# A change to a kernel

A Trainium2 kernel in Tile. Each change is traced through the code before it is run; then its result is given, and at the end why.

## The inputs

From the reference program:

~~~python
D_MODEL = 1024
BATCH = 1
SEQ = 1024
DEPTH = 1
N_ATTN_HEADS = 4
ATTN_HEAD_DIM = 64
ATTN_V_DIM = 2 * ATTN_HEAD_DIM
ATTN_QK_WIDTH = N_ATTN_HEADS * 2 * ATTN_HEAD_DIM
ATTN_WIDTH = N_ATTN_HEADS * ATTN_V_DIM
ROPE_THETA = 10000.0
Q_BLOCK = 128
CONV_WIDTH = 512
CONV_SIZE = 3
PEER_HEADS = 8
PEER_N_KEYS = 128
PEER_N_EXPERTS = PEER_N_KEYS * PEER_N_KEYS
PEER_HALF_DIM = 128
PEER_TOPK = 16
TOKEN_CHUNK = 128
NORM_EPS = 1e-6
IN_SIZES = (ATTN_QK_WIDTH, ATTN_QK_WIDTH, ATTN_WIDTH, CONV_WIDTH, CONV_WIDTH, CONV_WIDTH, D_MODEL, D_MODEL)
IN_WIDTH = 2 * ATTN_QK_WIDTH + ATTN_WIDTH + 3 * CONV_WIDTH + 2 * D_MODEL
kernel_name = "hybrid_diffattn_shortconv_peer_block"
_drawn_inputs = setup_inputs
def setup_inputs(seed: int = 0) -> dict:
    key = jax.random.key(seed)
    ks = jax.random.split(key, 20)
    f32 = jnp.float32
    n = lambda k, shape, sc: jax.random.normal(k, shape, f32) * sc
    return {
        "x": n(ks[0], (BATCH, SEQ, D_MODEL), 1.0),
        "attn_norm_w": 1.0 + n(ks[1], (DEPTH, D_MODEL), 0.01),
        "w_in": n(ks[2], (DEPTH, D_MODEL, IN_WIDTH), D_MODEL ** -0.5),
        "lambda_q1": n(ks[3], (DEPTH, ATTN_HEAD_DIM), 0.1),
        "lambda_k1": n(ks[4], (DEPTH, ATTN_HEAD_DIM), 0.1),
        "lambda_q2": n(ks[5], (DEPTH, ATTN_HEAD_DIM), 0.1),
        "lambda_k2": n(ks[6], (DEPTH, ATTN_HEAD_DIM), 0.1),
        "subln_w": 1.0 + n(ks[7], (DEPTH, ATTN_V_DIM), 0.01),
        "conv_w": n(ks[8], (DEPTH, CONV_SIZE, CONV_WIDTH), CONV_SIZE ** -0.5),
        "w_proj_attn": n(ks[9], (DEPTH, ATTN_WIDTH, D_MODEL), ATTN_WIDTH ** -0.5),
        "w_proj_conv": n(ks[10], (DEPTH, CONV_WIDTH, D_MODEL), CONV_WIDTH ** -0.5),
        "w_out": n(ks[11], (DEPTH, D_MODEL, D_MODEL), D_MODEL ** -0.5),
        "ffn_norm_w": 1.0 + n(ks[12], (DEPTH, D_MODEL), 0.01),
        "w_query": n(ks[13], (DEPTH, D_MODEL, PEER_HEADS * 2 * PEER_HALF_DIM), D_MODEL ** -0.5),
        "sub_keys": n(ks[14], (DEPTH, PEER_HEADS, 2, PEER_N_KEYS, PEER_HALF_DIM), PEER_HALF_DIM ** -0.5),
        "expert_u": n(ks[15], (DEPTH, PEER_N_EXPERTS, D_MODEL), D_MODEL ** -0.5),
        "expert_v": n(ks[16], (DEPTH, PEER_N_EXPERTS, D_MODEL), PEER_HEADS ** -0.5),
        "final_norm_w": 1.0 + n(ks[17], (D_MODEL,), 0.01),
    }
def setup_inputs(seed=0):
    import zlib
    import numpy as np
    out = dict(_drawn_inputs(seed))
    spreads = {}
    factors = {'attn_norm_w': 2.833,
     'lambda_q1': 12.741,
     'lambda_q2': 64.0,
     'subln_w': 40.488,
     'ffn_norm_w': 28.192,
     'final_norm_w': 33.034,
     'lambda_k1': 3.14}
    for name, (base, spread) in spreads.items():
        noise = np.random.default_rng([zlib.crc32(name.encode()), seed]).standard_normal(out[name].shape)
        drawn = base * np.exp(spread * noise) if base else spread * noise
        out[name] = __import__('jax').numpy.asarray(drawn.astype(out[name].dtype))
    for name, factor in factors.items():
        out[name] = (out[name] * factor).astype(out[name].dtype)
    return out
~~~

## The kernel

This version passes the check below. Parts that the changes do not touch are left out, as marked.

~~~python
from contextlib import ExitStack
import numpy as np
import concourse.bass as bass
import concourse.tile as tile
from concourse import mybir
from concourse._compat import with_exitstack
from concourse.masks import make_identity
F32 = mybir.dt.float32
BF16 = mybir.dt.bfloat16
F32R = mybir.dt.float32r
I32 = mybir.dt.int32
U32 = mybir.dt.uint32
AF = mybir.ActivationFunctionType
ALU = mybir.AluOpType
AX = mybir.AxisListType
PSUM = bass.MemoryType.PSUM
P = 128
S = 1024
D = 1024
NT = S // P
KD = D // P
GROUPS = ((0, 2), (2, 4), (6, 2))
DENSE = 1
GB = GROUPS[DENSE][1] * P
NB = GROUPS[DENSE][1]
B0 = GROUPS[DENSE][0]
ATILES = [t for g, (t0, n) in enumerate(GROUPS) if g != DENSE for t in range(t0, t0 + n)]
NH = 4
DH = 64
HM = 2 * NH
CW = 512
CT = CW // P
PH = 8
NK = 128
TOPK = 16
EPS = 1e-6
LAMBDA_INIT = 0.2
NEG = -3.0e38
KB = 2
NE = PH * TOPK
UVT = 5
# ... lines 42 to 50 stand in the diff
POOL_EVERY = (2, 2, 4, 4)
W_HOW = "pava"
TLS = True
ATT = ((8, 2), (6, 2), (4, 1))
@with_exitstack
def block_kernel(ctx, tc, x, wqkv, wcols, wpr, wo, wq, skT, uv, uT, an_w, fn_w, fin_w, sub_w,
                 conv_w, lq1, lk1, lq2, lk2, cosT, sinT, out):
    nc = tc.nc
    V, A, PL, PE, SP = nc.vector, nc.scalar, nc.gpsimd, nc.tensor, nc.sync
    left, right = ExitStack(), ExitStack()
    ctx.callback(left.close)
    ctx.callback(right.close)
    def pool(name, bufs=1, stack=None, **kw):
        return (stack or left).enter_context(tc.tile_pool(name=name, bufs=bufs, **kw))
    def rpool(name, bufs=1, stack=None):
        return (stack or right).enter_context(tc.tile_pool(name=name, bufs=bufs, side="right"))
    def pspool(name, bufs, stack):
        return pool(name, bufs, stack, space=PSUM)
    const = pool("const")
    tiny = pool("tiny", 4)
    idxp = pool("idxp", len(ATILES))
    dram = pool("dram", space=bass.MemoryType.DRAM)
    h_d = dram.tile([S, D], F32, name="h_d")
    hn_d = dram.tile([S, D], F32, name="hn_d")
    sc_d = dram.tile([S, 2 * PH * NK], F32, name="sc_d")
    xT_d = dram.tile([P, KD, S], F32, name="xT_d")
    kT_d = dram.tile([NH, P, 2, S], F32, name="kT_d")
    v_d = dram.tile([NH, P, NT, P], F32, name="v_d")
    hnT_d = dram.tile([P, KD, GB], F32, name="hnT_d")
# ... lines 80 to 84 left out
    iota = const.tile([P, NK], F32, name="iota")
    PL.iota(iota, pattern=[[1, NK]], base=0, channel_multiplier=0, allow_small_or_imprecise_dtypes=True)
    nlam = const.tile([P, 1], F32, name="nlam")
    def rows_bcast(pl, src, n, name):
        t = pl.tile([P, n], F32, name=name)
        SP.dma_start(out=t, in_=bass.AP(tensor=src.tensor, offset=src.offset, ap=[[0, P], [1, n]]))
        return t
    with ExitStack() as st:
# ... lines 93 to 96 left out
        for i in range(2):
            V.scalar_tensor_tensor(ltmp, lv[2 * i], 1.0, lv[2 * i + 1], op0=ALU.mult, op1=ALU.mult,
                                   accum_out=lsum[:, i:i + 1])
# ... lines 100 to 103 left out
    pro = ExitStack()
# ... lines 105 to 107 left out
    SP.dma_start(out=subw, in_=sub_w)
    V.tensor_scalar(subw, subw, 0.5 * (1.0 - LAMBDA_INIT), None, op0=ALU.mult)
    cw_t = pcon.tile([P, CT, 3], F32, name="cw_t")
    SP.dma_start(out=cw_t, in_=conv_w)
    cos_t = pcon.tile([P, NT, DH], F32, name="cos_t")
    SP.dma_start(out=cos_t, in_=cosT.rearrange("(n p) d -> p n d", p=P))
    sin_t = pcon.tile([P, NT, DH], F32, name="sin_t")
    SP.dma_start(out=sin_t, in_=sinT.rearrange("(n p) d -> p n d", p=P))
    halo = pcon.tile([P, len(GROUPS), KD, 2], F32, name="halo")
    zedge = pcon.tile([P, CT, 1], F32, name="zedge")
    ps = {}
    gens = []
    def start(gen, us):
        gens.append([gen, us, us])
        return gens[-1]
    def tick(us):
        for g in list(gens):
            g[1] -= us
            while g in gens and g[1] <= 0:
                g[1] += g[2]
                if next(g[0], "end") == "end":
                    gens.remove(g)
    def drain(g):
        if g in gens:
            gens.remove(g)
            for _ in g[0]:
                pass
# ... lines 135 to 140 left out
    def norm_rows(src, w_b, dst, junk, tag):
        ss = tiny.tile([P, 1], F32, name=f"ss_{tag}", tag=f"ss_{tag}")
        A.activation(junk, src, AF.Square, accum_out=ss)
        r = rstd_of(ss, D, 1, tag)
        V.scalar_tensor_tensor(dst, src, r, w_b, op0=ALU.mult, op1=ALU.mult)
    def four_transposes(dst, srcs):
        pt = ps['g'].tile([P, 4, P], F32, name="pt", tag="g")
        for k, s in enumerate(srcs):
            PE.transpose(out=pt[:, k, :], in_=s, identity=ident)
        A.copy(out=dst, in_=pt)
        tick(0.25)
    def transposes(src, dst, t0):
        for k0 in range(0, KD, 4):
            four_transposes(dst[:, k0:k0 + 4, t0:t0 + P],
                            [src[:, (k0 + k) * P:(k0 + k + 1) * P] for k in range(4)])
    def unit(wp, src, c):
        t = wp.tile([P, 2048], F32, name="w", tag="w")
        SP.dma_start(out=t, in_=src)
        return t.rearrange("p (k c) -> p k c", c=c)
    def units_k(wp, src, n):
        u = [unit(wp, src[n, i], 512) for i in range(2)]
        return [u[k // 4][:, k % 4, :] for k in range(KD)]
    def gemm(pd, lhs, rhs, us=0.853):
        n = len(lhs)
        for i in range(n):
            PE.matmul(pd, lhsT=lhs[i], rhs=rhs[i], start=i == 0, stop=i == n - 1)
        tick(us * n)
    def kts(t, sl):
        return [t[:, k, sl] for k in range(t.shape[1])]
    def row(wk, name):
        return wk.tile([P, D], F32, name=name, tag="row")
    def half(wk, name, n=512):
        return wk.tile([P, n], F32, name=name, tag="half")
    def rope(wk, pq, c, s):
        n = DH // 2
        pv = pq.rearrange("p (h d) -> p h d", d=DH)
        a, b = (half(wk, f"rope_{i}", pq.shape[1]) for i in "ab")
        av, bv = (t.rearrange("p (h d) -> p h d", d=DH) for t in (a, b))
        if len(c.shape) == 4:
            pv, av, bv = (t.rearrange("p (i m) d -> p i m d", m=2) for t in (pv, av, bv))
        V.tensor_tensor(out=av, in0=pv, in1=c, op=ALU.mult)
        V.tensor_tensor(out=bv[..., :n], in0=pv[..., n:], in1=s[..., :n], op=ALU.mult)
        V.tensor_tensor(out=bv[..., n:], in0=pv[..., :n], in1=s[..., n:], op=ALU.mult)
        V.tensor_add(a, a, b)
        return a.rearrange("p (h d) -> p h d", d=DH)
    def hm_transposes(st, dst):
        for h0 in range(0, st.shape[1], 4):
            four_transposes(dst[:, h0:h0 + 4, :],
                            [st[:, h0 + k].rearrange("p a d -> p (a d)") for k in range(4)])
    def stacked(wk, name, n=HM):
        t = wk.tile([P, D], F32R, name=name, tag="row")[:, :n * 2 * DH]
        return t.rearrange("p (h a d) -> p h a d", a=2, d=DH)
    def keys_values(xA):
        with ExitStack() as st:
            ps["g"] = pspool("ps_kv", 8, st)
# ... lines 196 to 294 stand in the diff
            wk = pool("convw", 5, stack=st)
            for ct in range(CT):
                if ct % 2 == 0:
                    wb, wc, wx = (unit(wring, wcols[2 * j + ct // 2], 256) for j in range(3))
                cs = slice((ct % 2) * P, (ct % 2 + 1) * P)
                z = wk.tile([P, n + 2], F32, name="z", tag="z", bufs=2)
                pc = ps['g'].tile([P, n], F32, name="pc", tag="g")
                gemm(pc, kts(wc, cs), allk)
                c = half(wk, "c", n)
                A.copy(out=c, in_=pc)
                px = ps['g'].tile([P, n], F32, name="px", tag="g")
                gemm(px, kts(wx, cs), allk)
                V.tensor_mul(z[:, 1:n + 1], px, c)
                if g == 0:
                    V.memset(z[:, 0:1], 0.0)
                else:
                    V.tensor_copy(out=z[:, 0:1], in_=zedge[:, ct, :])
                if g < len(GROUPS) - 1:
                    ph = ps['g'].tile([P, 4], F32, name="ph", tag="g")
                    for j, w in enumerate((wc, wx)):
                        gemm(ph[:, 2 * j:2 * j + 2], kts(w, cs), kts(halo[:, g], slice(0, 2)), 0.1)
                    hh = tiny.tile([P, 4], F32, name="hh", tag="hh")
                    V.tensor_copy(out=hh, in_=ph)
# ... lines 318 to 321 left out
                y = half(wk, "y", n)
                V.tensor_scalar(y, z[:, 0:n], cw_t[:, ct, 0:1], None, op0=ALU.mult)
                V.scalar_tensor_tensor(y, z[:, 1:n + 1], cw_t[:, ct, 1:2], y, op0=ALU.mult, op1=ALU.add)
                V.scalar_tensor_tensor(y, z[:, 2:n + 2], cw_t[:, ct, 2:3], y, op0=ALU.mult, op1=ALU.add)
                pb = ps['g'].tile([P, n], F32, name="pb", tag="g")
                gemm(pb, kts(wb, cs), allk)
                V.scalar_tensor_tensor(uTc[:, ct, :], pb, 0.5, y, op0=ALU.mult, op1=ALU.mult)
    def merge(n, wring, xT, j, src, mT):
        allk = kts(xT, slice(0, n))
        with ExitStack() as st:
            wk = pool("mrgw", 3, stack=st)
            for dt in range(KD):
                if dt % 4 == 0:
                    wp = unit(wring, wpr[j, dt // 4], 512)
                if dt % 2 == 0:
                    wg = unit(wring, wcols[6 + 4 * j + dt // 2], 256)
                pg = ps['g'].tile([P, n], F32, name="pg", tag="g")
                gemm(pg, kts(wg, slice((dt % 2) * P, (dt % 2 + 1) * P)), allk)
                sg = half(wk, "sg", n)
                A.activation(sg, pg, AF.Tanh, scale=0.5)
                py = ps['g'].tile([P, n], F32, name="py", tag="g")
                gemm(py, kts(wp, slice((dt % 4) * P, (dt % 4 + 1) * P)), kts(src, slice(0, n)))
                dst = mT[:, dt, :] if j == 1 else sg
                V.scalar_tensor_tensor(dst, sg, 1.0, py, op0=ALU.add, op1=ALU.mult)
                if j == 0:
                    PL.tensor_add(mT[:, dt, :], mT[:, dt, :], sg)
    def mix(t0, nt, keep_hn, wring, mT, hnT):
        with ExitStack() as st:
            wk = pool("mixw", 6, stack=st)
            fn_b = rows_bcast(pool("mixn", stack=st), fn_w, D, "fn_b")
            xts = []
            for i in range(nt):
# ... lines 354 to 364 stand in the diff
                        SP.dma_start(out=h_d[tt * P:(tt + 1) * P, :], in_=xt)
                        hn = row(wk, "hn")
# ... lines 367 to 397 stand in the diff
        V.max_index(out=i16[:, 0:8], in_max=v16[:, 0:8], in_values=vals)
        V.match_replace(out=tmp, in_to_replace=v16[:, 0:8], in_values=vals, imm_value=NEG)
        V.max(out=v16[:, 8:16], in_=tmp)
        V.max_index(out=i16[:, 8:16], in_max=v16[:, 8:16], in_values=tmp)
    def select_gen(small, tt, ev, gw):
        hh = PH // 2
        sh = [P, hh, TOPK, TOPK]
        s3 = [P, hh, TOPK]
        t = small
        for a in range(2):
            sc = t([P, PH, NK], F32, "sc")
            SP.dma_start(out=sc, in_=sc_d[tt * P:(tt + 1) * P, a * PH * NK:(a + 1) * PH * NK]
                         .rearrange("p (h c) -> p h c", c=NK))
            sv, si = t([P, PH, TOPK], F32, "sv"), t([P, PH, TOPK], U32, "si")
            for hp in range(PH):
                top16(t, sc[:, hp, :], NK, sv[:, hp, :], si[:, hp, :])
                yield
            sf = t([P, PH, TOPK], F32, "sf")
            V.tensor_copy(out=sf, in_=si)
            svv = sv.rearrange("p (h q) k -> p h q k", q=2)
            sfv = sf.rearrange("p (h q) k -> p h q k", q=2)
            tv, ti = t(s3, F32, "tv"), t(s3, U32, "ti")
            cd = t(sh, F32, "cd")
            V.tensor_tensor(out=cd, in0=svv[:, :, 0, :].unsqueeze(3).broadcast_to(sh),
                            in1=svv[:, :, 1, :].unsqueeze(2).broadcast_to(sh), op=ALU.add)
            yield
            for h in range(hh):
                top16(t, cd[:, h].rearrange("p a b -> p (a b)"), TOPK * TOPK, tv[:, h, :], ti[:, h, :])
                yield
            for j, (op, n) in enumerate(((ALU.logical_shift_right, 4), (ALU.bitwise_and, 15))):
                pi, pf = t(s3, U32, "pi"), t(s3, F32, "pf")
                V.tensor_scalar(pi, ti, n, None, op0=op)
                V.tensor_copy(out=pf, in_=pi)
                oh = t(sh, F32, "cd")
                V.tensor_tensor(out=oh, in0=pf.unsqueeze(3).broadcast_to(sh),
                                in1=iota[:, :TOPK].unsqueeze(1).unsqueeze(1).broadcast_to(sh), op=ALU.is_equal)
                PL.tensor_tensor(out=oh, in0=oh, in1=sfv[:, :, j, :].unsqueeze(2).broadcast_to(sh), op=ALU.mult)
                V.tensor_reduce(out=ev[j][:, a * 64:(a + 1) * 64].rearrange("p (h k) -> p h k", k=TOPK), in_=oh,
                                axis=AX.X, op=ALU.add)
                yield
            dv = t(s3, F32, "dv")
            V.tensor_tensor(out=dv, in0=tv, in1=tv[:, :, 0:1].broadcast_to(s3), op=ALU.subtract)
            A.activation(tv, dv, AF.Exp)
            zz = t([P, hh], F32, "zz")
            V.tensor_reduce(out=zz, in_=tv, axis=AX.X, op=ALU.add)
            V.reciprocal(out=zz, in_=zz)
            V.tensor_tensor(out=gw[:, a * 64:(a + 1) * 64].rearrange("p (h k) -> p h k", k=TOPK), in0=tv,
                            in1=zz.unsqueeze(2).broadcast_to(s3), op=ALU.mult)
            yield
    def experts_of(small):
        return [small([P, NE], F32, f"e{j}") for j in range(2)]
    def arena(gat):
        free = [gat.tile([P, 2 * D], F32, name="uvt", tag="uvt", bufs=UVT) for _ in range(2)]
        used, made = [0, 0], {}
        def t(shape, dt, name):
            if name not in made:
                n = int(np.prod(shape[1:]))
                b = next(b for b in range(2) if used[b] + n <= 2 * D)
                made[name] = free[b][:, used[b]:used[b] + n]
                used[b] += n
            v = made[name].bitcast(dt)
            names = "abcd"[:len(shape) - 1]
            if len(names) == 1:
                return v
            return v.rearrange(f"p ({' '.join(names)}) -> p {' '.join(names)}",
                               **{x: k for x, k in zip(names, shape[1:])})
        return t
    def select_a(gat, tiles):
        for tt in tiles:
            idx = idxp.tile([P, NE], I32, name="idx", tag="idx")
            gw = idxp.tile([P, NE], F32, name="gw", tag="gw")
            t = arena(gat)
            ev = experts_of(t)
# ... lines 471 to 485 stand in the diff
            for b in range(P // WT):
                buf = wf.tile([P, NK, WT], F32, name="wbuf", tag="wbuf", bufs=1)
                for q in range(0, WT, WQ):
# ... lines 489 to 496 stand in the diff
                        if how == "a":
                            A.activation(o1[:, t, :], iota, AF.Abs, bias=n1[:, tk])
                            A.activation(o1[:, t, :], o1[:, t, :], AF.Relu, scale=nw[:, tk], bias=w[:, tk])
# ... lines 500 to 513 stand in the diff
                yield
            tt, idx, gw = sels[c]
            hn = gat.tile([P, D], F32, name="hng", tag="hng")
            SP.dma_start(out=hn, in_=hn_d[tt * P:(tt + 1) * P, :])
            acc = gat.tile([P, D], F32, name="acc", tag="acc")
            SP.dma_start(out=acc, in_=h_d[tt * P:(tt + 1) * P, :])
# ... lines 520 to 567 stand in the diff
            merge(n, wring, xT, 1, uTc, mT)
# ... lines 569 to 598 stand in the diff
    hp = pool("hp")
    hacc = hp.tile([P, NB, D], F32, name="hacc")
    SP.dma_start(out=hacc, in_=h_d[B0 * P:B0 * P + GB, :].rearrange("(i p) d -> p i d", p=P))
    hh = hp.tile([P, KD, GB], F32R, name="hnh")
    hl = hp.tile([P, KD, GB], F32R, name="hnl")
    with ExitStack() as st:
        hr = pool("hr", 4, stack=st)
        for k in range(0, KD, 2):
            t = hr.tile([P, 2, GB], F32, name="hraw", tag="hraw")
            SP.dma_start(out=t, in_=hnT_d[:, k:k + 2, :])
# ... lines 609 to 615 stand in the diff
        A.copy(out=hi, in_=t)
        lo = dn.tile(shape, F32R, name=f"{tag}l", tag=f"{tag}l", bufs=bufs)
        eng.tensor_sub(lo, t, hi.bitcast(F32))
        return hi, lo
    def passes(ps, lhs, rhs, first, last):
        n = len(lhs)
        for k in range(n):
            for j, (a, b) in enumerate(((0, 0), (0, 1), (1, 0))):
                PE.matmul(ps, lhsT=lhs[k][a], rhs=rhs[k][b],
                          start=first and k == 0 and j == 0, stop=last and k == n - 1 and j == 2)
        tick(0.213 * 3 * n)
    wts = {}
    def expert_in(i):
        b = i // BLK
        if i % BLK == 0:
            wts[b] = dn.tile([P, GB // WT, BLK, WT], F32, name="wt", tag="wt", bufs=1)
            SP.dma_start(out=wts[b], in_=w_d[:, :, i:i + BLK, :].rearrange("c p i t -> p c i t"))
        ur = dn.tile([P, D], F32, name="ur", tag="ur", bufs=2)
        SP.dma_start(out=ur, in_=uT[i])
        u = split(ur, "uh", 2, [P, D], PL)
        z = ps_z.tile([P, GB], F32, name="z", tag="z")
        passes(z, [(u[0][:, k * P:(k + 1) * P], u[1][:, k * P:(k + 1) * P]) for k in range(KD)],
               [(hh[:, k, :], hl[:, k, :]) for k in range(KD)], True, True)
        p = dn.tile([P, GB], F32, name="pr", tag="pr", bufs=1)
        A.activation(p, z, AF.Gelu)
        V.tensor_mul(p.rearrange("p (c t) -> p c t", t=WT), p.rearrange("p (c t) -> p c t", t=WT),
                     wts[b][:, :, i % BLK, :])
        return split(p, "ph", 5, [P, GB], V)
    def expert_v(i):
        vr = dn.tile([P, D], F32, name="vr", tag="vr", bufs=2)
        SP.dma_start(out=vr, in_=uv[i * P:(i + 1) * P, D:])
        return split(vr, "vh", 4, [P, D], V)
    def expert_out(pv, vv):
        for t in range(NB):
            for hf in range(2):
                ds = slice(hf * 512, (hf + 1) * 512)
                ps = ps_v.tile([P, 512], F32, name="pout", tag="v")
# ... lines 653 to 655 left out
    pv, vv = [], []
    for i in range(NK):
        pv.append(expert_in(i))
        if i % BLK == 0 and i:
            expert_out(pv[:BLK], vv)
            pv, vv = pv[BLK:], []
        vv.append(expert_v(i))
    expert_out(pv, vv)
    drain(gather)
# ... lines 665 to 667 left out
        SP.dma_start(out=out[(B0 + t) * P:(B0 + t + 1) * P, :], in_=y)
# ... lines 669 to 678 left out
def kernel(**inputs):
# ... lines 680 to 708 left out
    args = [nc.dram_tensor(k, v.shape, mybir.dt.from_np(v.dtype), kind="ExternalInput").ap() for k, v in arrays.items()]
    args.append(nc.dram_tensor("out_0", (S, D), F32, kind="ExternalOutput").ap())
# ... lines 711 to 714 left out
~~~

## The check

Each version is built for the chip and then run in the instruction-level simulator with its race detector on. The run must end, and the outputs must be finite and agree with the reference within bounds. A version can fail by a data race, a semaphore race, a deadlock, NaN or inf, wrong values, a read of memory that it has not written, or a refusal by the build. The simulator fills memory that was never written with NaN and refuses most reads of bytes that still belong to an earlier tile. Tile gives a tile its slot at its first write; tiles of one tag take their slots in the order in which the code first writes them, while other ready work may be reordered; a deadlock over slots is found when the kernel is built.

## Change 1, to the kernel above

~~~diff
--- before.py
+++ after.py
@@ -42,9 +42,9 @@
 BLK = 4
 WT = 32
 WQ = 8
-GATHER_B = 5.9
-GATHER_A = 8.0
-GATHER_DENSE = 10.4
+GATHER_PRO = (0, 3.0, 6.0)
+GATHER_ATT = 10.0
+GATHER_DENSE = 5.2
 SEL_STEP = 1.5
 W_STEP = 2.6
 LATER = 0
@@ -196,99 +196,165 @@
             wk = pool("kvw", 10, stack=st)
             wp = pool("kvwt", 4, stack=st)
             an_b = rows_bcast(pool("kvn", stack=st), an_w, D, "an_b")
-            wkk = units_k(wp, wqkv, 1)
-            wv = units_k(wp, wqkv, 2)
-            for tt in range(NT):
+            def x_norm(tt):
+                xt = wk.tile([P, D], F32, name="xt", tag="xt", bufs=3)
+                SP.dma_start(out=xt, in_=x[tt * P:(tt + 1) * P, :])
+                xn = row(wk, "xn")
+                norm_rows(xt, an_b, xn, xn, "x")
+                return xn
+            def x_transposes(tt, xn):
                 if tt < GROUPS[0][1]:
                     dst, t0 = xA, tt * P
                 else:
                     dst, t0 = row(wk, "xTs").rearrange("p (k t) -> p k t", t=P), 0
-                xt = row(wk, "xt")
-                SP.dma_start(out=xt, in_=x[tt * P:(tt + 1) * P, :])
-                xn = row(wk, "xn")
-                norm_rows(xt, an_b, xn, xn, "x")
                 transposes(xn, dst, t0)
                 if tt >= GROUPS[0][1]:
-                    SP.dma_start(out=xT_d[:, :, tt * P:(tt + 1) * P], in_=dst)
+                    PL.dma_start(out=xT_d[:, :, tt * P:(tt + 1) * P], in_=dst)
                 for g, (g0, _) in enumerate(GROUPS[1:]):
                     if tt == g0:
                         V.tensor_copy(out=halo[:, g], in_=dst[:, :, 0:2])
-                lhs = kts(dst, slice(t0, t0 + P))
-                pk = ps['g'].tile([P, HM * DH], F32, name="pk", tag="g")
+                return kts(dst, slice(t0, t0 + P))
+            xn = x_norm(0)
+            wkk = units_k(wp, wqkv, 1)
+            wv = units_k(wp, wqkv, 2)
+            lhs = x_transposes(0, xn)
+            for tt in range(NT):
+                pk = ps["g"].tile([P, HM * DH], F32, name="pk", tag="g")
                 gemm(pk, lhs, wkk)
+                if tt < NT - 1:
+                    xn = x_norm(tt + 1)
+                pv = ps["g"].tile([P, NH * P], F32, name="pv", tag="g")
+                gemm(pv, lhs, wv)
                 bc = [t[:, tt, :].unsqueeze(1).broadcast_to([P, HM, DH]) for t in (cos_t, sin_t)]
                 kr = rope(wk, pk, *bc)
                 kst = stacked(wk, "kst")
                 A.copy(out=kst[:, :, 0, :], in_=kr)
                 V.tensor_sub(kst[:, :, 1, :], kr, kst[:, :, 0, :].bitcast(F32))
+                if tt < NT - 1:
+                    lhs = x_transposes(tt + 1, xn)
                 kt = row(wk, "kt").rearrange("p (h t) -> p h t", t=P)
                 hm_transposes(kst.bitcast(F32), kt)
-                pv = ps['g'].tile([P, NH * P], F32, name="pv", tag="g")
-                gemm(pv, lhs, wv)
                 vt = half(wk, "vt").rearrange("p (h e) -> p h e", e=P)
                 A.copy(out=vt, in_=pv.rearrange("p (h e) -> p h e", e=P))
                 for h in range(NH):
-                    SP.dma_start(out=kT_d[h, :, :, tt * P:(tt + 1) * P], in_=kt[:, 2 * h:2 * h + 2, :])
-                SP.dma_start(out=v_d.rearrange("h p n e -> p h n e")[:, :, tt, :], in_=vt)
+                    PL.dma_start(out=kT_d[h, :, :, tt * P:(tt + 1) * P], in_=kt[:, 2 * h:2 * h + 2, :])
+                PL.dma_start(out=v_d.rearrange("h p n e -> p h n e")[:, :, tt, :], in_=vt)
     def attention(t0, nt, wring, xT, aT, rows, kvb):
         n = nt * P
         with ExitStack() as st:
             wk = pool("attw", rows, stack=st)
-            qp = pool("attq", 1, stack=st)
+            hk = pool("atth", 4, stack=st)
+            qp = pool("attq", 2, stack=st)
             kvp = pool("attkv", kvb, stack=st)
             w = units_k(wring, wqkv, 0)
             bc = [t[:, t0:t0 + nt, :].unsqueeze(2).broadcast_to([P, nt, 2, DH]) for t in (cos_t, sin_t)]
-            for h in range(NH):
-                kT = kvp.tile([P, 2, S], F32R, name="kT", tag="kT")
-                PL.dma_start(out=kT, in_=kT_d[h])
-                vk = kvp.tile([P, NT, P], F32, name="vk", tag="vk")
-                SP.dma_start(out=vk, in_=v_d[h])
-                pq = ps['g'].tile([P, n], F32, name="pq", tag="g")
+            def load_k(h):
+                if h < NH and h not in kTs:
+                    kTs[h] = kvp.tile([P, 2, S], F32R, name="kT", tag="kT")
+                    PL.dma_start(out=kTs[h], in_=kT_d[h])
+            def load_v(h):
+                if h < NH and h not in vks:
+                    vks[h] = kvp.tile([P, NT, P], F32, name="vk", tag="vk")
+                    SP.dma_start(out=vks[h], in_=v_d[h])
+            def queries(h):
+                pq = ps["g"].tile([P, n], F32, name="pq", tag="g")
                 for i in range(nt):
                     gemm(pq[:, i * P:(i + 1) * P], kts(xT, slice(i * P, (i + 1) * P)),
                          [u[:, h * P:(h + 1) * P] for u in w], 0.213)
-                qr = rope(wk, pq, *bc)
+                    if i < nt - 1:
+                        yield
+                qr = rope(hk, pq, *bc)
                 qh, ql = stacked(wk, "qh", 2 * nt), stacked(wk, "ql", 2 * nt)
                 A.activation(qh, qr.unsqueeze(2).broadcast_to([P, 2 * nt, 2, DH]), AF.Copy, scale=DH ** -0.5)
                 for d in range(2):
                     V.scalar_tensor_tensor(ql[:, :, d, :], qr, DH ** -0.5, qh[:, :, d, :].bitcast(F32),
                                            op0=ALU.mult, op1=ALU.subtract)
+                yield
                 qT = qp.tile([P, 2, 2 * nt, P], F32R, name="qT", tag="qT")
                 for j, s in enumerate((qh, ql)):
                     hm_transposes(s.bitcast(F32), qT[:, j])
-                at = half(wk, "at", n).rearrange("p (i e) -> p i e", e=P)
-                ss = tiny.tile([P, nt], F32, name="ss_a", tag="ss_a")
-                for i in range(nt):
-                    pm, rz = [], tiny.tile([P, 2], F32, name="rz", tag="rz")
-                    zs = tiny.tile([P, 2], F32, name="zs", tag="zs")
-                    for m in range(2):
-                        pss = ps['s'].tile([P, S], F32, name="ps", tag="s")
-                        for hf in range(2):
-                            for j in range(2):
-                                PE.matmul(pss[:, hf * 512:(hf + 1) * 512], lhsT=qT[:, j, 2 * i + m, :],
-                                          rhs=kT[:, m, hf * 512:(hf + 1) * 512], start=j == 0, stop=j == 1)
-                        tick(0.853)
-                        nm = tiny.tile([P, 1], F32, name="nm", tag="nm")
-                        V.tensor_reduce(out=nm, in_=pss, axis=AX.X, op=ALU.max, negate=True)
-                        p = row(wk, f"p{m}")
-                        A.activation(p, pss, AF.Exp, bias=nm, accum_out=zs[:, m:m + 1])
-                        pm.append(p)
-                    V.reciprocal(out=rz, in_=zs)
-                    V.scalar_tensor_tensor(rz[:, 1:2], rz[:, 1:2], nlam, zs[:, 0:1], op0=ALU.mult, op1=ALU.mult)
-                    V.scalar_tensor_tensor(pm[0], pm[1], rz[:, 1:2], pm[0], op0=ALU.mult, op1=ALU.add)
-                    dT = row(wk, "dT").rearrange("p (k t) -> p k t", t=P)
-                    transposes(pm[0], dT, 0)
-                    po = ps['g'].tile([P, P], F32, name="po", tag="g")
-                    gemm(po, kts(dT, slice(0, P)), kts(vk, slice(0, P)), 0.213)
-                    A.activation(at[:, i, :], po, AF.Copy, scale=rz[:, 0:1])
-                    jk = tiny.tile([P, P], F32, name="jk", tag="jk", bufs=1)
-                    A.activation(jk, at[:, i, :], AF.Square, accum_out=ss[:, i:i + 1])
+                qs[h] = qT
+            def scores_of(h, i):
+                pss = []
+                for m in range(2):
+                    pt = ps["s"].tile([P, S], F32, name="ps", tag="s")
+                    for hf in range(2):
+                        for j in range(2):
+                            PE.matmul(pt[:, hf * 512:(hf + 1) * 512], lhsT=qs[h][:, j, 2 * i + m, :],
+                                      rhs=kTs[h][:, m, hf * 512:(hf + 1) * 512], start=j == 0, stop=j == 1)
+                    tick(0.853)
+                    pss.append(pt)
+                return pss
+            def exps(pss):
+                zs = tiny.tile([P, 2], F32, name="zs", tag="zs")
+                pm = []
+                for m in range(2):
+                    nm = tiny.tile([P, 1], F32, name="nm", tag="nm")
+                    V.tensor_reduce(out=nm, in_=pss[m], axis=AX.X, op=ALU.max, negate=True)
+                    p = row(wk, f"p{m}")
+                    A.activation(p, pss[m], AF.Exp, bias=nm, accum_out=zs[:, m:m + 1])
+                    pm.append(p)
+                return pm, zs
+            def difference(pm, zs):
+                rz = tiny.tile([P, 2], F32, name="rz", tag="rz")
+                V.reciprocal(out=rz, in_=zs)
+                V.scalar_tensor_tensor(rz[:, 1:2], rz[:, 1:2], nlam, zs[:, 0:1], op0=ALU.mult, op1=ALU.mult)
+                V.scalar_tensor_tensor(pm[0], pm[1], rz[:, 1:2], pm[0], op0=ALU.mult, op1=ALU.add)
+                return rz
+            def head_out(h):
+                at, ss = ats[h]
                 r = rstd_of(ss, P, nt, "a")
                 V.tensor_mul(at, at, r.unsqueeze(2).broadcast_to([P, nt, P]))
-                pt = ps['g'].tile([P, n], F32, name="pt", tag="g")
+                yield
+                pt = ps["g"].tile([P, n], F32, name="pt", tag="g")
                 for i in range(nt):
                     PE.transpose(out=pt[:, i * P:(i + 1) * P], in_=at[:, i, :], identity=ident)
                 A.activation(aT[:, h, :], pt, AF.Copy, scale=subw)
+            qs, kTs, vks, ats, side = {}, {}, {}, {}, []
+            load_k(0)
+            load_v(0)
+            def side_step():
+                while side:
+                    if next(side[0], "end") != "end":
+                        return
+                    side.pop(0)
+            for _ in queries(0):
+                pass
+            seq = [(h, i) for h in range(NH) for i in range(nt)]
+            pm, zs = exps(scores_of(0, 0))
+            for k, (h, i) in enumerate(seq):
+                if i == 0:
+                    at = half(hk, "at", n).rearrange("p (i e) -> p i e", e=P)
+                    ats[h] = at, tiny.tile([P, nt], F32, name="ss_a", tag="ss_a")
+                    if h + 1 < NH:
+                        if kvb > 1:
+                            load_k(h + 1)
+                            load_v(h + 1)
+                        side.append(queries(h + 1))
+                at, ss = ats[h]
+                p0 = pm[0]
+                rz = difference(pm, zs)
+                if nt == 2 or i == nt - 1:
+                    while h + 1 < NH and h + 1 not in qs and i == nt - 1:
+                        side_step()
+                if i == nt - 1:
+                    load_k(h + 1)
+                pss = scores_of(*seq[k + 1]) if k + 1 < len(seq) else None
+                dT = row(wk, "dT").rearrange("p (k t) -> p k t", t=P)
+                transposes(p0, dT, 0)
+                if pss:
+                    pm, zs = exps(pss)
+                side_step()
+                po = ps["g"].tile([P, P], F32, name="po", tag="g")
+                gemm(po, kts(dT, slice(0, P)), kts(vks[h], slice(0, P)), 0.213)
+                A.activation(at[:, i, :], po, AF.Copy, scale=rz[:, 0:1])
+                jk = tiny.tile([P, P], F32, name="jk", tag="jk", bufs=1)
+                A.activation(jk, at[:, i, :], AF.Square, accum_out=ss[:, i:i + 1])
+                if i == nt - 1:
+                    load_v(h + 1)
+                    side.append(head_out(h))
+            while side:
+                side_step()
     def conv(g, n, wring, xT, uTc):
         allk = kts(xT, slice(0, n))
         with ExitStack() as st:
@@ -354,11 +420,12 @@
                 tt = t0 + i
                 xts.append(row(wk, "xt2"))
                 SP.dma_start(out=xts[i], in_=x[tt * P:(tt + 1) * P, :])
+            later = []
             for j in range(2):
                 w = units_k(wring, wo, j)
                 for i in range(nt):
                     tt, xt = t0 + i, xts[i]
-                    ph = ps['g'].tile([P, 512], F32, name="ph2", tag="g")
+                    ph = ps["g"].tile([P, 512], F32, name="ph2", tag="g")
                     gemm(ph, kts(mT, slice(i * P, (i + 1) * P)), w)
                     V.tensor_add(xt[:, j * 512:(j + 1) * 512], ph, xt[:, j * 512:(j + 1) * 512])
                     if j == 1:
@@ -367,31 +434,39 @@
                         norm_rows(xt, fn_b, hn, hn, "h")
                         if keep_hn:
                             SP.dma_start(out=hn_d[tt * P:(tt + 1) * P, :], in_=hn)
-                        transposes(hn, hnT, i * P)
-    def scores(t0, nt, wring, hnT):
+                        if later:
+                            transposes(*later.pop(0))
+                        later.append((hn, hnT, i * P))
+            transposes(*later.pop(0))
+    def scores(t0, nt, wring, hnT, sk, done):
         with ExitStack() as st:
             wk = pool("scow", 4, stack=st)
-            sk = pool("scok", stack=st).tile([P, 2 * PH, NK], F32, name="sk")
-            SP.dma_start(out=sk, in_=skT)
             n = 2 * P
+            def finish(q, dst, hp):
+                pc = ps["g"].tile([P, 2, NK], F32, name="pcs", tag="g")
+                for i in range(2):
+                    PE.matmul(pc[:, i, :], lhsT=q[:, i * P:(i + 1) * P], rhs=sk[:, hp, :], start=True, stop=True)
+                tick(0.427)
+                s = half(wk, "scs", n).rearrange("p (i c) -> p i c", c=NK)
+                A.copy(out=s, in_=pc)
+                A.dma_start(out=dst[:, :, hp * NK:(hp + 1) * NK], in_=s)
             for i0 in range(0, nt, 2):
+                later = []
                 r0 = (t0 + i0) * P
                 dst = sc_d[r0:r0 + n, :].rearrange("(i p) c -> p i c", p=P)
                 for hp in range(2 * PH):
                     if hp % 2 == 0:
                         w = unit(wring, wq[hp // 2], 256)
-                    pq = ps['g'].tile([P, n], F32, name="pq2", tag="g")
+                    pq = ps["g"].tile([P, n], F32, name="pq2", tag="g")
                     gemm(pq, kts(w, slice((hp % 2) * P, (hp % 2 + 1) * P)),
                          kts(hnT, slice(i0 * P, i0 * P + n)), 0.427)
                     q = half(wk, "qp", n)
                     A.copy(out=q, in_=pq)
-                    pc = ps['g'].tile([P, 2, NK], F32, name="pcs", tag="g")
-                    for i in range(2):
-                        PE.matmul(pc[:, i, :], lhsT=q[:, i * P:(i + 1) * P], rhs=sk[:, hp, :], start=True, stop=True)
-                    tick(0.427)
-                    s = half(wk, "scs", n).rearrange("p (i c) -> p i c", c=NK)
-                    A.copy(out=s, in_=pc)
-                    SP.dma_start(out=dst[:, :, hp * NK:(hp + 1) * NK], in_=s)
+                    if later:
+                        finish(*later.pop(0))
+                    later.append((q, dst, hp))
+                finish(*later.pop(0))
+                done(i0)
     def top16(small, vals, n, v16, i16):
         tmp = small([P, n], F32, f"tk{n}")
         V.max(out=v16[:, 0:8], in_=vals)
@@ -471,15 +546,28 @@
             yield from select_gen(t, tt, ev, gw)
             V.scalar_tensor_tensor(idx, ev[0], float(NK), ev[1], op0=ALU.mult, op1=ALU.add)
             sels.append((tt, idx, gw))
-    def weights_gen(small, wf):
+    chosen, sels = [], []
+    state = {"sel": []}
+    def select_b(t, tiles):
+        for tt in tiles:
+            ev = [state["wfe"].tile([P, NE], F32, name=f"e{j}", tag=f"e{j}", bufs=2) for j in range(3)]
+            yield from select_gen(t, tt, ev[:2], ev[2])
+            chosen.append(ev)
+    def weights_gen(wf):
+        later = []
+        def finish(buf, q, o1, o2):
+            for t in range(0, WQ, 4):
+                pw = ps["w"].tile([P, 4, NK], F32, name="pw", tag="w")
+                for u in range(4):
+                    PE.matmul(pw[:, u, :], lhsT=o2[:, t + u, :], rhs=o1[:, t + u, :], start=True, stop=True)
+                A.copy(out=buf[:, :, q + t:q + t + 4], in_=pw.rearrange("p t i -> p i t"))
         for c in range(NB):
-            ev = experts_of(small)
-            gw = small([P, NE], F32, "gwB")
-            yield from select_gen(small, B0 + c, ev, gw)
-            pt = ps['w'].tile([P, 4, P], F32, name="ptw", tag="w")
-            for j, s in enumerate((*ev, gw)):
+            while c >= len(chosen):
+                yield
+            pt = ps["w"].tile([P, 4, P], F32, name="ptw", tag="w")
+            for j, s in enumerate(chosen[c]):
                 PE.transpose(out=pt[:, j, :], in_=s, identity=ident)
-            tr = wf.tile([P, 5, P], F32, name="tr", tag="tr", bufs=1)
+            tr = wf.tile([P, 5, P], F32, name="tr", tag="tr", bufs=2)
             A.copy(out=tr[:, 0:3, :], in_=pt[:, 0:3, :])
             A.activation(tr[:, 3:5, :], pt[:, 0:3:2, :], AF.Copy, scale=-1.0)
             i1, i2, w, n1, nw = (tr[:, j, :] for j in range(5))
@@ -489,8 +577,6 @@
                     t0 = b * WT + q
                     o1 = wf.tile([P, WQ, NK], F32, name="o1", tag="o1")
                     o2 = wf.tile([P, WQ, NK], F32, name="o2", tag="o2")
-                    V.tensor_tensor(out=o2, in0=i2[:, t0:t0 + WQ].unsqueeze(2).broadcast_to([P, WQ, NK]),
-                                    in1=iota.unsqueeze(1).broadcast_to([P, WQ, NK]), op=ALU.is_equal)
                     for t in range(WQ):
                         tk = slice(t0 + t, t0 + t + 1)
                         how = W_HOW[t % len(W_HOW)]
@@ -500,14 +586,14 @@
                         else:
                             e = V if how == "v" else PL
                             e.tensor_scalar(o1[:, t, :], iota, i1[:, tk], w[:, tk], op0=ALU.is_equal, op1=ALU.mult)
-                    for t in range(0, WQ, 4):
-                        pw = ps['w'].tile([P, 4, NK], F32, name="pw", tag="w")
-                        for u in range(4):
-                            PE.matmul(pw[:, u, :], lhsT=o2[:, t + u, :], rhs=o1[:, t + u, :], start=True, stop=True)
-                        A.copy(out=buf[:, :, q + t:q + t + 4], in_=pw.rearrange("p t i -> p i t"))
+                    V.tensor_tensor(out=o2, in0=i2[:, t0:t0 + WQ].unsqueeze(2).broadcast_to([P, WQ, NK]),
+                                    in1=iota.unsqueeze(1).broadcast_to([P, WQ, NK]), op=ALU.is_equal)
+                    if later:
+                        finish(*later.pop(0))
+                    later.append((buf, q, o1, o2))
                     yield
+                finish(*later.pop(0))
                 SP.dma_start(out=w_d[c * (P // WT) + b], in_=buf)
-    sels = []
     def gather_gen(gat):
         for c in range(len(ATILES)):
             while c >= len(sels):
@@ -520,48 +606,66 @@
             junk = gat.tile([P, D], BF16, name="junk", tag="junk")
             acc2 = gat.tile([P, D], F32, name="acc2", tag="acc2")
             PL.memset(acc2, 0.0)
-            for kb in range(0, NE, KB):
-                zt = tiny.tile([P, KB], F32, name="zt", tag="zt")
+            steps = NE // KB
+            pend = None
+            for n in range(steps + 1):
                 tiles = []
-                for k in range(KB):
+                for k in range(KB if n < steps else 0):
                     t = gat.tile([P, 2 * D], F32, name="uvt", tag="uvt", bufs=UVT)
                     PL.indirect_dma_start(out=t[:], out_offset=None, in_=uv,
-                                          in_offset=bass.IndirectOffsetOnAxis(ap=idx[:, kb + k:kb + k + 1], axis=0))
+                                          in_offset=bass.IndirectOffsetOnAxis(
+                                              ap=idx[:, n * KB + k:n * KB + k + 1], axis=0))
                     tiles.append(t)
-                with tc.high_priority(offset=-LATER):
+                if pend:
+                    kb = (n - 1) * KB
+                    zt = tiny.tile([P, KB], F32, name="zt", tag="zt")
                     for k in range(KB):
-                        V.scalar_tensor_tensor(junk, tiles[k][:, 0:D], 1.0, hn, op0=ALU.mult, op1=ALU.mult,
+                        V.scalar_tensor_tensor(junk, pend[k][:, 0:D], 1.0, hn, op0=ALU.mult, op1=ALU.mult,
                                                accum_out=zt[:, k:k + 1])
                     wt = tiny.tile([P, KB], F32, name="wt", tag="wt")
                     A.activation(wt, zt, AF.Gelu)
+                    yield
                     V.tensor_mul(wt, wt, gw[:, kb:kb + KB])
                     for k in range(KB):
-                        vv = tiles[k][:, D:2 * D]
+                        vv = pend[k][:, D:2 * D]
                         if (kb + k) % POOL_EVERY[c] == 0:
                             A.activation(vv, vv, AF.Copy, scale=wt[:, k:k + 1])
                             PL.tensor_add(acc2, acc2, vv)
                         else:
                             V.scalar_tensor_tensor(acc, vv, wt[:, k:k + 1], acc, op0=ALU.mult, op1=ALU.add)
-                yield
+                    yield
+                pend = tiles
             V.tensor_add(acc, acc, acc2)
             norm_rows(acc, fin_b, acc, junk, "o")
             SP.dma_start(out=out[tt * P:(tt + 1) * P, :], in_=acc)
-    gather = sel = None
-    selst = ExitStack()
+    gather = sel = wgt = None
+    selst, wfs = ExitStack(), ExitStack()
     ctx.push(selst)
+    ctx.push(wfs)
+    xbs = pro.enter_context(ExitStack())
+    xTB = pool("xTB", stack=xbs).tile([P, KD, GB], F32, name="xTB")
+    def pace(us):
+        if gather:
+            gather[1] = min(gather[1], us)
+            gather[2] = us
     for g, (t0, nt) in enumerate(GROUPS):
         n = nt * P
         with ExitStack() as st:
             wring = pool(f"wring{g}", 3, stack=st)
             grp = pool(f"grp{g}", stack=st)
-            xT = grp.tile([P, KD, n], F32, name="xT", tag="actT")
+            if g == DENSE:
+                xT = hnT = xTB
+            else:
+                xT = grp.tile([P, KD, n], F32, name="xT", tag="actT")
             if g == 0:
                 keys_values(xT)
+                SP.dma_start(out=xTB, in_=xT_d[:, :, B0 * P:B0 * P + GB])
+            elif g != DENSE:
+                SP.dma_start(out=xT, in_=xT_d[:, :, t0 * P:t0 * P + n])
             ps["g"], ps["s"] = pspool(f"ps_g{g}", 4 if g < 2 else 2, st), pspool(f"ps_s{g}", 2, st)
             if g == 2:
                 ps["w"] = pspool("ps_w", 2, st)
-            if g:
-                SP.dma_start(out=xT, in_=xT_d[:, :, t0 * P:t0 * P + n])
+                wgt = start(weights_gen(rpool("wf", 2, stack=wfs)), W_STEP)
             uTc = grp.tile([P, CT, n], F32, name="uTc", tag="au")
             conv(g, n, wring, xT, uTc)
             mT = grp.tile([P, KD, n], F32, name="mT", tag="mT")
@@ -569,30 +673,42 @@
             if g == 1:
                 drain(sel)
             aT = grp.tile([P, NH, n], F32, name="aT", tag="au")
+            pace(GATHER_ATT)
             attention(t0, nt, wring, xT, aT, *ATT[g])
+            pace(GATHER_PRO[g])
             merge(n, wring, xT, 0, aT, mT)
-            hnT = grp.tile([P, KD, n], F32, name="hnT", tag="actT")
+            if g != DENSE:
+                hnT = grp.tile([P, KD, n], F32, name="hnT", tag="actT")
+            sk = pool("scok", stack=st).tile([P, 2 * PH, NK], F32, name="sk")
+            SP.dma_start(out=sk, in_=skT)
             mix(t0, nt, g != DENSE, wring, mT, hnT)
-            scores(t0, nt, wring, hnT)
+            def done(i0):
+                if g == 1:
+                    if i0 == 0:
+                        selp = rpool("selB", stack=selst)
+                        def small(shape, dt, name):
+                            return selp.tile(shape, dt, name=name, tag=name)
+                        state["small"] = small
+                        state["wfe"] = rpool("wfe", stack=selst)
+                    state["sel"].append(start(select_b(state["small"], range(t0 + i0, t0 + i0 + 2)), SEL_STEP))
+            scores(t0, nt, wring, hnT, sk, done)
             if g == 2:
-                drain(sel)
+                for x_ in state["sel"]:
+                    drain(x_)
+                drain(wgt)
                 wfs.close()
                 selst.close()
             if g == DENSE:
                 SP.dma_start(out=hnT_d, in_=hnT)
+        if g == DENSE:
+            xbs.close()
         if g == 0:
             gat = rpool("gat")
             fin_b = rows_bcast(gat, fin_w, D, "fin_b")
             sel = start(select_a(gat, range(t0, t0 + nt)), SEL_STEP)
-            gather = start(gather_gen(gat), GATHER_B)
+            gather = start(gather_gen(gat), GATHER_PRO[1])
         elif g == 1:
-            selp = rpool("selB", stack=selst)
-            def small(shape, dt, name):
-                return selp.tile(shape, dt, name=name, tag=name)
-            wfs = ExitStack()
-            ctx.push(wfs)
-            sel = start(weights_gen(small, rpool("wf", 2, stack=wfs)), W_STEP)
-            gather[2] = GATHER_A
+            pace(GATHER_PRO[2])
     pro.close()
     ps_z = pspool("ps_z", 2, left)
     ps_v = pspool("ps_v", 4, left)
@@ -609,7 +725,7 @@
             A.copy(out=hh[:, k:k + 2, :], in_=t)
             V.tensor_sub(hl[:, k:k + 2, :], t, hh[:, k:k + 2, :].bitcast(F32))
     sel = start(select_a(gat, range(GROUPS[2][0], NT)), SEL_STEP)
-    gather[2] = GATHER_DENSE
+    pace(GATHER_DENSE)
     dn = pool("dn")
     def split(t, tag, bufs, shape, eng):
         hi = dn.tile(shape, F32R, name=tag, tag=tag, bufs=bufs)
~~~

### Trace

1. Diff inventory, in order.
- Constants: `GATHER_PRO`, `GATHER_ATT`, `GATHER_DENSE = 5.2` pace the gather; `SEL_STEP = 1.5` stays.
- `keys_values`: split into `x_norm` and `x_transposes`, `xt` gets its own tag with 3 slots, spill DMAs move to `PL`.
- `attention`: generators `queries` and `head_out`, new pool `atth` (4 slots, tag `half`), `attq` with 2 slots, scores issued one step ahead.
- `mix`, `scores`: transposes and key products delayed by one; `sk` passed in; score stores on `A`; callback `done(i0)`.
- `select_b`: new, tags `e0..e2` in `wfe` with 2 slots; `weights_gen` reads `chosen`, delays `finish`, `tr` has 2 slots.
- `gather_gen`: one step of lookahead over the `uvt` tiles.
- Main loop: `xTB` shared as `xT` and `hnT` for the dense group; `selB` opened in `done`; up to two `select_b` generators started; `wf` opened in group 2.

2. `keys_values`. At trip 0, `xn` and `lhs` exist before the loop. Trip tt makes `pk`, then `x_norm(tt+1)`, `pv`, then `lhs` for tt+1 after `gemm(pv, lhs, wv)`. At tt=7 neither is made. Each `lhs` is written before its reads. For `halo`, tt=2 and tt=6 still copy `dst[:, :, 0:2]`.

3. `attention`, group 2 with `ATT[2]` giving kvb=1 and nt=2. Does the single `kT` slot block? `scores_of(h, 1)` is issued at trip i=0; at i=1, `load_k(h + 1)` follows it and precedes `scores_of(h+1, 0)`. `vk` is reloaded by `load_v(h + 1)` only after the `gemm(po, ...)` of i=1. `qs[h+1]` is forced by the `while` loop before it is read. At the last k, `pss` is None and `pm` is not rebuilt. Each single slot is turned over after its last reader.

4. `atth` has 4 slots. First writes go rope_a, rope_b (head 0), at0, rope_a, rope_b (head 1), at1, and so on. Head 2's ropes need earlier buffers, and by code order at most at0 and at1 can still be in use then, which leaves two of the four. `side` is first in, first out, so `head_out(0)` runs before `queries(2)`. No stall there.

5. `mix` and `scores`. `later` holds one item and is emptied after the loop, so all of `hnT` is written. In `scores`, hp=0 queues, hp=1 finishes 0, and `finish(*later.pop(0))` closes hp=15 before `done(i0)`. The `sc_d` rows of that pair are therefore issued before the selection starts; Tile tracks that DRAM tile.

6. `done` for g=1, nt=4: i0=0 starts `select_b(small, range(2, 4))`; i0=2 starts `select_b(small, range(4, 6))`. Both get the same `state["small"]`, whose pool is `rpool("selB", stack=selst)` with bufs=1, and `small` tags by name. Can both generators be alive at once, and in what state?

7. Steps per tile in `select_gen`: for each `a`, 8 yields for the first top16 calls, 1 for `cd`, 4 for the second, 2 for j, 1 at the end: 16. A tile takes 32, a generator 64.

8. Time from `done(0)` to `done(2)`: per hp, `gemm(..., 0.427)` over 8 gives 3.416, plus `tick(0.427)` in `finish`: 3.843. Sixteen give 61.488. With period 1.5 that is 40 advances, leaving 0.012. The first generator (G1) stands in tile 3, a=0, with its eight key top16 calls traced. It is not finished, and nothing drains it before the second (G2) starts; `drain(x_)` comes only late in group 2.

9. Does the order of `chosen` break? G1 has 24 advances left and G2 needs 32 for its first tile at the same rate. Tiles are appended 2, 3, 4, 5, matching `c`.

10. Group 2's conv starts with `gemm(pc, ...)` at 0.853 × 8 = 6.824. `tick` runs G1 first: advances at 0.012, 1.512, 3.012, 4.512, 6.012, five of them: `cd` and four 256-wide top16 calls. G1's `sc`, `sv` and `si` have now had their last readers. G2 advances at 1.5, 3, 4.5, 6: it loads its `sc`, takes `sv` and `si`, and does top16 for hp=0..3. These tags turn over cleanly so far.

11. The next gemm (`px`), to 13.648: G1 advances at 7.512, 9.012, 10.512, 12.012, 13.512. Three finish a=0. The fourth enters a=1: new `sc` (DMA), new `sv`, `si`, and a `tk128` tile for hp=0; the fifth does hp=1. G2 then advances with hp=4, making another `tk128` tile.

12. Slots, each tag having one:
- G1's new `sc` cannot be written until G2's `sc` is released, which needs G2's hp=4..7 readers.
- `V.max(out=v16[:, 0:8], in_=vals)` of G1 needs that `sc`, and `sv` as well, which G2 still owns until its `cd` addition.
- G1's `V.match_replace(out=tmp, ...)` reads this `v16` and `vals`, so its `tk128` write waits too.
- G2's hp=4 `tk128` tile comes after G1's two in code order, and tiles of one tag are first written in that order. It waits for G1.

13. Could reordering undo the loop? G2's hp=4 `V.max` may run early, but its `V.match_replace` and the second `V.max(out=v16[:, 8:16], in_=tmp)` need the `tk128` slot in turn. G2's `sc` keeps an outstanding reader, that match_replace. The loop is G1 `sc` → G2 hp=4 → `tk128` order → G1 hp=0 → G1 `sc`. No engine speed removes it. `drain` only changes how the Python trace continues after these instructions are recorded.

14. Remaining places. `weights_gen` waits by yielding until `chosen` grows, and both selections are drained before it. `e` tiles of tile 4 reuse the slots of tile 2 after the `ptw` transposes. `o2` is written before `finish` reads it, and the last `finish` precedes the DMA of `buf`. In `gather_gen`, at most 2 pending and 2 new `uvt` tiles live in 5 slots; n=64 loads none and consumes the last pair. `wfs` closes before `selst`, innermost first. `xTB` as `hnT` is written after the conv, attention and merge readers. The SBUF total cannot be formed from the printed lines.

15. Weighing: the only fault found is the crossed single-slot tags in `selB`. It follows from fixed tick counts and is met when the kernel is scheduled, before any simulated value. The forecast is a slot deadlock found by the build.

Verdict before the run: it deadlocks (chance of passing: 10 in 100).

### Result

The version deadlocked.

~~~text
DeadlockException: Deadlock detected!
Tile sc_6837 (needed by I-6838, InstDMACopy from kernel.py::484) is waiting for a slot of tag 'sc' (without tag= or offset=, a tile's tag is its name) of pool 'selB' (bufs=1); all of that tag's slots are held by sc_6712.
If the tiles on a line above must be live at the same time, raise bufs= for their tag or give some of them another tag.
  line 827, in kernel: with tile.TileContext(nc, schedule_with_timeline_sim=TLS) as tc:
~~~

## Trying a fix

Steps 11 to 13 found it. By their order, I-6838 loads `sc_6837`, the first `select_b` generator's `sc` for `a` = 1 of tile 3; the holder `sc_6712` is the second generator's for tile 4. With one slot (`bufs=1`) per tag, letting the selections take turns avoids this crossing.

~~~diff
--- before.py
+++ after.py
@@ -550,4 +550,6 @@
     state = {"sel": []}
     def select_b(t, tiles):
+        while len(chosen) < tiles[0] - B0:
+            yield
         for tt in tiles:
             ev = [state["wfe"].tile([P, NE], F32, name=f"e{j}", tag=f"e{j}", bufs=2) for j in range(3)]
~~~

The second generator idles until `chosen` holds tiles 2 and 3, so every `selB` tag is used by one selection at a time. It starts about 36 units into group 2, after `weights_gen` has traced the transposes that free tile 2's `e` slots. Draining in list order ends the wait, and no space is added. The remaining risk is a hidden fault in group 2 or the SBUF total. Chance of passing: 82 in 100.

The patched version passed the check.

The patched version was not run on a chip. Its run bears out that the two selections crossed over the single slots of `selB`. It does not show that every interleaving there deadlocks: the stretch in step 10 is clean. The wait cures the crossing. It gives up the interleaving of the two `select_b` generators; the second yields idly until tiles 2 and 3 are in `chosen`, and the rest of the change stays. Draining the first generator in `done`, before the second starts, would be another place, which was not tried.

## Why change 1 failed

The rule that decides is the check's own: tiles of one tag are first written in code order, and a tile gets its slot at that write. Two traces that interleave over single-slot tags can therefore each hold what the other needs. Before the change one `weights_gen` ran `select_gen` for one tile after another, so `small` never served two selections at once.

On a chip. The build stops while the instructions are being ordered, so no program exists and nothing reaches a chip.

The trace in hindsight. The forecast of a slot deadlock was right, and by the real cause. Steps 10 to 13 decided it and hold. The result settles step 6's question: both generators are alive together, and over one slot per tag their interleaving crosses. That the message's pair of tiles is the pair of step 12 rests on their order and stays likely. Step 14 counts only the gather's own `uvt` tiles. `arena` takes two more under the same tag while `select_a` works on another tile, so up to six can be asked of five slots; no deadlock followed from that in the patched version. The SBUF total stayed open in step 14; the build of the patched version shows only that its own layout fits.

To carry over. When a change starts a second generator over a pool whose tags have too few slots for both, count the ticks to see whether the first is still alive. If it is, follow two shared tags through the interleaved trace and look for a tile that waits on a reader queued behind it in the other tag.
